# A change to a kernel

A Trainium2 kernel in raw Bass. Each change is traced through the code before it is run; then its result is given, and at the end why.

## The inputs

From the reference program:

~~~python
D_MODEL = 1024
BATCH = 1
SEQ = 256
DEPTH = 2
POOL_WIDTH = D_MODEL // 4
POOL_WINDOWS = (2, 4, 8, 16)
POOL_GROUPS = len(POOL_WINDOWS)
POOL_GROUP_DIM = POOL_WIDTH // POOL_GROUPS
CONV_WIDTH = D_MODEL // 4
CONV_K = 3
HEAD_DIM = 64
ATTN_HEADS = 8
ATTN_WIDTH = ATTN_HEADS * HEAD_DIM
ROPE_DIM = HEAD_DIM // 4
ROPE_THETA = 500000.0
MOBA_BLOCK = 256
MOBA_TOPK = 3
Q_CHUNK = 32
N_BRANCH = 3
IN_WIDTH = POOL_WIDTH + 3 * CONV_WIDTH + 3 * ATTN_WIDTH + N_BRANCH * D_MODEL
D_FF = -(-8 * D_MODEL // (3 * 256)) * 256
EPS = 1e-6
NEG = -1e30
POS_OFFSET_MAX = 1024
CHUNK = 64
Q_BLOCK = 128
MLA_HEADS = 8
DIFF_HEADS = 4
FOX_HEADS = 4
D_MIX = (MLA_HEADS + DIFF_HEADS + FOX_HEADS) * HEAD_DIM
MLA_Q_RANK = 384
MLA_KV_RANK = 256
MLA_NOPE = 64
MLA_ROPE = 32
MLA_V = HEAD_DIM
DIFF_QK = HEAD_DIM // 2
DIFF_V = HEAD_DIM
DIFF_ROT = DIFF_QK // 4
DIFF_W = DIFF_HEADS * HEAD_DIM
FOX_W = FOX_HEADS * HEAD_DIM
N_EXPERTS = 16
N_GROUPS = 4
GROUP_SIZE = N_EXPERTS // N_GROUPS
def setup_inputs(seed=0):
    out = dict(first_inputs(seed))
    for name, value in second_inputs(seed + 1).items():
        if name != "x":
            out[name + "_2"] = value
    return out
def setup_inputs(seed=0):
    import zlib
    import numpy as np
    out = dict(_drawn_inputs(seed))
    spreads = {}
    factors = {'q_norm_w': 4.896,
     'k_norm_w': 3.933,
     'mla_q_norm_g_2': 8.0,
     'mla_kv_norm_g_2': 6.269,
     'diff_lam_q1_2': 3.51,
     'diff_lam_k1_2': 6.007,
     'diff_subln_g_2': 2.831}
    for name, (base, spread) in spreads.items():
        noise = np.random.default_rng([zlib.crc32(name.encode()), seed]).standard_normal(out[name].shape)
        drawn = base * np.exp(spread * noise) if base else spread * noise
        out[name] = jnp.asarray(drawn.astype(out[name].dtype))
    for name, factor in factors.items():
        out[name] = (out[name] * factor).astype(out[name].dtype)
    return out
~~~

## The kernel

This version passes the check below. Parts that the changes do not touch are left out, as marked.

~~~python
from contextlib import ExitStack
import numpy as np
import concourse.bass as bass
from concourse import mybir
F32 = mybir.dt.float32
F32R = mybir.dt.float32r
I32 = mybir.dt.int32
ALU = mybir.AluOpType
ACT = mybir.ActivationFunctionType
AX = mybir.AxisListType
P = 128
T = 256
D = 1024
KD = D // P
NT = T // P
LAYERS = 2
COLS = 512
UNITS = 4 * COLS
RAW = 3
SPLIT = 3
EPS = 1e-6
HEADS = 8
HD = 64
ROT = 16
# ... lines 25 to 53 left out
G_LAYER = len(RING1)
# ... lines 55 to 73 left out
MH, MQ, MN = 8, 96, 64
DH, DW, DROT = 4, 32, 8
FH, FW = 4, 66
NE, FE = 16, 512
ALPHA = (2 * LAYERS) ** 0.25
CAP = 64
# ... lines 80 to 84 left out
S2_OUT = S2_UKV + 2
S2_MOE = S2_OUT + 4
# ... lines 87 to 96 stand in the diff
J2_MOE = J2_OUT + 2
# ... lines 98 to 102 left out
AJ = MH + 2 * DH + FH
JOBS = [MH + i for i in range(2 * DH)] + list(range(MH)) + [MH + 2 * DH + i for i in range(FH)]
FIRST_DIFF, FIRST_MLA, FIRST_FOX = 0, 2 * DH, 2 * DH + MH
# ... lines 106 to 116 left out
    def __init__(self, sem, per, prime=0, per2=0):
        self.sem, self.per, self.prime, self.per2 = sem, per, prime, per2
    def at(self, l, k):
        return self.sem, l * self.per + (k + self.prime)
    def at2(self, l, k):
        return self.sem, l * self.per2 + (k + self.prime + LAYERS * self.per)
# ... lines 123 to 144 left out
def constants():
    ident = np.eye(P, dtype=np.float32)
# ... lines 147 to 162 left out
    return {"c_fold": fold, "c_ident": ident, "c_mask": mask, "c_mask2": mask2, "c_tri": tri, "c_count": count.reshape(P, 2 * T),
            "c_slot": rows(np.tile(np.arange(1, CAP + 1), 2).astype(np.float32)), "c_freq": rows(freq), "c_order": rows(order), "c_lam": rows(lam)}
def program(nc, A, out):
    with ExitStack() as top:
        def sb(name, shape, dt=F32, ctx=top):
            return ctx.enter_context(nc.sbuf_tensor(name, shape, dt))
        def sem(name):
            return top.enter_context(nc.semaphore(name))
        def counted(name, per, prime=0, per2=0):
            return Count(sem(name), per, prime, per2)
        gp = top.enter_context(nc.psum_tensor("gp", [P, 2, NT, COLS], F32))
        mp = top.enter_context(nc.psum_tensor("mp", [P, 4, COLS], F32))
# ... lines 175 to 183 left out
        xt_lo = sb("xt_lo", [P, KD, T], F32R, ctx=turned)
        turned.close()
# ... lines 186 to 193 stand in the diff
        NF = (ROT + KR + DROT) // 2
# ... lines 195 to 207 left out
        one = ExitStack()
# ... lines 209 to 244 left out
        two = ExitStack()
# ... lines 246 to 251 left out
        h_lo = sb("h_lo", [P, NT, D], F32R, ctx=two)
# ... lines 253 to 257 left out
        subg = sb("subg", [P, LAYERS, HD], ctx=two)
# ... lines 259 to 265 stand in the diff
        lamt = sb("lamt", [P, 2, DW], ctx=two)
# ... lines 267 to 271 left out
        pr = sb("pr", [P, NT, IN2], ctx=two)
# ... lines 273 to 275 left out
# ... lines 276 to 282 stand in the diff
# ... lines 283 to 293 left out
        dg = sb("dg", [P, NT, NE], ctx=two)
        slots = sb("slots", [P, 2 * CAP], ctx=two)
        key = sb("key", [P, NT, NE], ctx=two)
# ... lines 297 to 306 left out
        sc2 = sb("sc2", [P, 3, 3 * P], ctx=heads)
        pt2 = sb("pt2", [P, 3 * P], ctx=heads)
# ... lines 309 to 332 stand in the diff
# ... lines 333 to 358 left out
# ... lines 359 to 371 stand in the diff
# ... lines 372 to 395 left out
# ... lines 396 to 408 stand in the diff
# ... lines 409 to 417 left out
        y_taken = counted("y_taken", 0, 0, 4)
        chosen = counted("chosen", 0, 0, 1)
        chosen_sum = counted("chosen_sum", 0, 0, 1)
# ... lines 421 to 439 stand in the diff
        v_chain = sem("v_chain")
# ... lines 441 to 478 left out
        def expert_weights(l, e, i):
            if i < 4:
                rows = A["exp_w_gate_2" if i % 2 == 0 else "exp_w_up_2"][l, e, 4 * P * (i // 2):4 * P * (i // 2 + 1), :]
# ... lines 482 to 487 left out
# ... lines 488 to 499 stand in the diff
            return S2_MOE + (EXP_UNITS - 6 + i if e == NE - 1 else 6 * e + 4 + i)
# ... lines 501 to 522 left out
        MOD_BANK = (0, 1, 0, 0, 0, 2)
        MOD_COL = (0, 0, 0, 0, KD, 0)
        bank_gu, bank_y, bank_tr, bank_xg = gp[:, 0, 0, :], gp[:, 0, 1, :], gp[:, 1, 0, :], gp[:, 1, 1, :]
# ... lines 526 to 533 stand in the diff
        def chunks_of_tile(bank):
            return bank.rearrange("p (k t) -> p k t", k=4)
# ... lines 536 to 539 left out
        def _(sp):
            sp.dma_start(ident[:, :], A["c_ident"]).then_inc(ident_in, 16)
            sp.dma_start(crows[:, :], A["c"][0].rearrange("(a p) -> a p", p=P)).then_inc(c_in, 16)
# ... lines 543 to 562 left out
            for l in range(LAYERS):
                for g, item in enumerate(RING1):
# ... lines 565 to 569 left out
                    if item[0] == "ada" and item[1] >= 6 * ADA:
                        sp.sem_inc(column_0, 1)
                        if l < LAYERS - 1:
                            load_group(item, l, g)
                        else:
                            sp.sem_inc(landed[g % RAW].sem, 16)
                    else:
                        load_group(item, l, g)
            for l in range(LAYERS):
# ... lines 579 to 587 stand in the diff
                for s in range(S2_MOE):
# ... lines 589 to 659 left out
        def _(act):
# ... lines 661 to 820 left out
            for l in range(LAYERS):
                def split(s, l=l):
                    _, units, cols = weights2(s, l)
                    part, there, _, before = ring2(s)
# ... lines 825 to 834 left out
                def take(q, dst):
                    act.wait_ge(*w_used.at2(l, job2_end(q) + 1))
                    act.activation(dst, gp[:, q % 2, 0, 0:dst.shape[-1]], ACT.Copy).then_inc(pair_free[q % 2].sem, 1)
# ... lines 838 to 841 left out
                def attend(i):
                    if turned_here(i):
                        act.wait_ge(*t2_done.at2(l, turn_of(i) + 1))
                        w = turn_width(i)
# ... lines 846 to 861 stand in the diff
# ... lines 862 to 919 left out
                for b in (1, 3):
                    act.wait_ge(*tr_done.at2(l, X2_H + b + 1))
                    act.activation(xf[:, 2 * b:2 * b + 2, :], chunks(mp[:, b, :]), ACT.Copy).then_inc(xf_act.sem, 1)
# ... lines 923 to 925 left out
                def last_use(e, i):
                    _, _, read, before = ring2(unit_at(e, i))
# ... lines 928 to 948 stand in the diff
# ... lines 949 to 951 left out
                def every_expert():
                    with act.Fori(0, NE) as e:
                        act.wait_ge(*gu_done.at2(l, e + 1))
# ... lines 955 to 961 stand in the diff
# ... lines 962 to 964 left out
                with act.Else():
# ... lines 966 to 972 stand in the diff
                    split(1, l + 1)
        @block.vector
        def _(dve):
            chain = [0]
            def link(ins, base=0):
                chain[0] += 1
# ... lines 979 to 985 stand in the diff
                dve.wait_ge(*landed[g % RAW].at(l, 16 * (g // RAW + 1)))
# ... lines 987 to 1434 left out
            for l in range(LAYERS):
# ... lines 1436 to 1458 left out
                def attend(i):
# ... lines 1460 to 1477 stand in the diff
                                dst = oa[:, t, HD * job:HD * (job + 1)]
                            elif job < MH + 2 * DH:
# ... lines 1480 to 1483 left out
# ... lines 1484 to 1490 stand in the diff
# ... lines 1491 to 1495 left out
                    dve.tensor_reduce(lame[:, :], lamt[:, :, :], AX.X, ALU.add).then_inc(lam_sum.sem, 1)
# ... lines 1497 to 1537 left out
# ... lines 1538 to 1544 stand in the diff
                    if stage == 2:
                        lk(dve.tensor_reduce(rt[:, 0:pairs].rearrange("p (t h) -> p t h", t=NT), od[:, :, :].rearrange("p t (h d) -> p t h d", d=HD), AX.X, ALU.add))
                        dve.tensor_scalar(rv[:, 0:pairs], rt[:, 0:pairs], 1.0 / HD, EPS, ALU.mult, ALU.add).then_inc(rv2_ready.sem, 1)
                    if stage == 3:
                        reciprocal_root(pairs, rs2_ready.at2(l, 2), lk)
                        lk(dve.tensor_tensor(d1h, d1h, rr[:, 0:pairs].rearrange("p (t h) -> p t h", t=NT).unsqueeze(3).broadcast_to((P, NT, DH, HD)), ALU.mult))
                        dve.tensor_tensor(d1h, d1h, subc[:, :].unsqueeze(1).unsqueeze(1).broadcast_to((P, NT, DH, HD)), ALU.mult).then_inc(oa_ready.sem, 1)
# ... lines 1552 to 1683 left out
                lk(dve.tensor_scalar(many[:, :], many[:, :], float(CAP), None, ALU.is_gt))
                dve.tensor_copy(dense_i[:, :], many[:, :]).then_inc(flag_ready.sem, 1)
# ... lines 1686 to 1724 stand in the diff
                        for j in range(2):
                            ins = dve.scalar_tensor_tensor(out=by_pairs(cen[:, t, :], j), in0=in_pairs(x[:, t, :], j), scalar=ALPHA,
                                                           in1=by_pairs(y, j), op0=ALU.mult, op1=ALU.add)
                            ins.then_inc(y_taken.sem, 1)
                    dve.wait_ge(*y_taken.at2(l, 4))
# ... lines 1730 to 1734 left out
                def every_expert():
# ... lines 1736 to 1744 left out
                    with dve.Fori(0, NE) as e:
# ... lines 1746 to 1754 left out
                        for n in range(2):
                            ys = cen[:, :, COLS * n:COLS * (n + 1)]
# ... lines 1757 to 1763 stand in the diff
# ... lines 1764 to 1773 left out
        def _(pe):
# ... lines 1775 to 1977 left out
            for l in range(LAYERS):
# ... lines 1979 to 2031 left out
                def scores(j):
                    w = job_width(JOBS[j])
# ... lines 2034 to 2058 stand in the diff
                    if turned_here(i):
# ... lines 2060 to 2064 left out
                for s in range(S2_UQ):
# ... lines 2066 to 2073 left out
                    if s == 8:
                        pe.wait_ge(*mla_ready.at2(l, 1))
                        for b in range(3):
                            turn(mp[:, b, :], pr, 2 * P * b, 2 if b < 2 else 1).then_inc(tr_done.sem, 1)
# ... lines 2078 to 2081 left out
                    attend(s - S2_UQ + 1)
# ... lines 2083 to 2089 stand in the diff
                attend(AJ + 2)
                pe.wait_ge(*ft_lo.at2(l, X2_O + 2))
                product(S2_OUT)
# ... lines 2093 to 2099 stand in the diff
                product(S2_OUT + 2, (0,)).then_inc(tile_done.sem, 1)
                product(S2_OUT + 3, (0,)).then_inc(tile_done.sem, 1)
# ... lines 2102 to 2129 left out
                for t in range(NT):
                    mm = pe.matmul(small[:, 2 * NE:3 * NE], ones[:, :], picked[:, t, :], start=t == 0, stop=t == 1)
                mm.then_inc(chosen_sum.sem, 1)
# ... lines 2133 to 2143 stand in the diff
                        part, there, read, before = ring2(unit_at(e, i + n))
                        pe.wait_ge(*there.at2(l, 16 * (before + 1)))
                        units.append((parts_of(part, 4, COLS), read))
                    for c in range(4):
                        for n, (w, read) in enumerate(units):
                            columns = slice(CAP * order[n], CAP * (order[n] + 1))
                            mm = pe.matmul(bank[columns, :], a[:, chunk0 + c, column0:column0 + CAP], w[:, c, :],
                                           start=first and c == 0, stop=last and c == 3)
# ... lines 2152 to 2158 stand in the diff
                        part, there, read, before = ring2(unit_at(e, i))
                        pe.wait_ge(*there.at2(l, 16 * (before + 1)))
                        w = parts_of(part, 2, D)
                        for c in range(2):
                            chunk = 2 * (i - 4) + c
                            for n in range(2):
                                mm = pe.matmul(bank_y[CAP * n:CAP * (n + 1), :], ag[:, CAP * chunk:CAP * (chunk + 1)], w[:, c, COLS * n:COLS * (n + 1)],
                                               start=chunk == 0, stop=chunk == 3)
# ... lines 2167 to 2207 stand in the diff
                        pe.wait_ge(*ax_ready.at2(l, e))
                        gate_up(e, 0)
# ... lines 2210 to 2215 stand in the diff
                        down(e - 1)
# ... lines 2217 to 2219 left out
                    scatter(NE - 1).then_inc(y_done.sem, 1)
                    for c in (gu_done, ab2_turned, down_done):
                        pe.sem_inc(c.sem, NE)
                def every_expert():
                    for e in range(NE):
                        pe.wait_ge(*y_added.at2(l, e + 1))
                        for i in range(6):
# ... lines 2227 to 2233 left out
                            part, there, read, before = ring2(unit_at(e, i))
# ... lines 2235 to 2248 left out
                            if i in (3, 5):
                                done = (gu_done, down_done)[i // 5]
                                mm.then_inc(done.sem, 1)
                                pe.wait_ge(*done.at2(l, e + 1))
# ... lines 2253 to 2259 stand in the diff
                dense = pe.value_load(dense_i[0:1, 0:1], min_val=0, max_val=1)
# ... lines 2261 to 2269 left out
def kernel(**inputs):
# ... lines 2271 to 2278 left out
    for name, a in arrays.items():
        A[name.removeprefix("in_")] = nc.dram_tensor(name, a.shape, mybir.dt.from_np(a.dtype), kind="ExternalInput").ap()
# ... lines 2281 to 2283 left out
~~~

## The check

Each version is built for the chip and then run in the instruction-level simulator with its race detector on. The run must end, and the outputs must be finite and agree with the reference within bounds. A version can fail by a data race, a semaphore race, a deadlock, NaN or inf, wrong values, a read of memory that it has not written, or a refusal by the build. The simulator fills memory that was never written with NaN and refuses most reads of bytes that still belong to an earlier tile.

## Change 1, to the kernel above

~~~diff
--- before.py
+++ after.py
@@ -87,10 +87,13 @@
 S2_LAYER = S2_MOE
 assert S2_MOE % SPLIT == 0 and SPLIT == RAW
 EXP_UNITS = 6 * NE
-DEEP = 4 * RAW
-TURNS = EXP_UNITS // DEEP
-assert EXP_UNITS % DEEP == 0
-GROUP = 8
+LATE = 2
+SLOTS = LATE + 4 * RAW
+def slot_uses(m):
+    return len(range(m, EXP_UNITS, SLOTS))
+GROUP = 4
+GROUPS = NE // GROUP
+PAIRS = KD // 2
 J2_UQ = IN2_JOBS
 J2_UKV = J2_UQ + 2
 J2_OUT = J2_UKV + 2
@@ -186,8 +189,12 @@
         xfs = ExitStack()
         xf = sb("xf", [P, KD, T], ctx=xfs)
         xfs.close()
-        xg_first = sb("xg_first", [P, KD, GROUP * CAP])
-        ft = sb("ft", [P, 2, 2 * T])
+        xg = sb("xg", [P, 2, KD, GROUP * CAP])
+        fts = ExitStack()
+        ft = sb("ft", [P, 2, 2 * T], ctx=fts)
+        fts.close()
+        yx_hi = sb("yx_hi", [P, COLS], F32R)
+        yx_lo = sb("yx_lo", [P, COLS], F32R)
         ident = sb("ident", [P, P])
         ones = sb("ones", [P, P])
         mask = sb("mask", [P, 3 * P])
@@ -259,7 +266,10 @@
         fbias = sb("fbias", [P, LAYERS, FH], ctx=two)
         rw = sb("rw", [P, KD, 32], ctx=two)
         fold = sb("fold", [P, NE], ctx=two)
-        lparts = sb("lparts", [P, T], ctx=two)
+        routed = ExitStack()
+        lparts = sb("lparts", [P, T], ctx=routed)
+        routed.close()
+        back = sb("back", [P, T], F32R, ctx=two)
         rbias = sb("rbias", [P, NE], ctx=two)
         cgc = sb("cgc", [P, CQ + CKV], ctx=two)
         subc = sb("subc", [P, HD], ctx=two)
@@ -276,7 +286,7 @@
         rt1 = sb("rt1", [P, NT * MH * KR], ctx=latent)
         rt2 = sb("rt2", [P, NT * MH * KR], ctx=latent)
         latent.close()
-        xg_second = sb("xg_second", [P, KD, GROUP * CAP], ctx=two)
+        raw_late = sb("raw_late", [P, LATE, UNITS], ctx=two)
         nmax2 = sb("nmax2", [P, 3, NT], ctx=two)
         rsum2 = sb("rsum2", [P, 3, NT], ctx=two)
         rinv2 = sb("rinv2", [P, 3, NT], ctx=two)
@@ -309,24 +319,25 @@
         heads.close()
         raw_more = sb("raw_more", [P, RAW, UNITS], ctx=two)
         h_hi = sb("h_hi", [P, NT, D], F32R, ctx=two)
-        pick = sb("pick", [P, NT, GROUP * CAP], F32R, ctx=two)
+        pick = sb("pick", [P, 2, NT, GROUP * CAP], F32R, ctx=two)
         two.close()
         sg2, ab2 = pr[:, :, 0:COLS], pr[:, :, COLS:2 * COLS]
-        ag, yx = pr[:, 0, COLS:COLS + 4 * CAP], pr[:, 0, D:D + COLS]
+        ag = pr[:, 0, COLS:COLS + 4 * CAP]
         gx, ax = pr[0:CAP, 1, 0:COLS], pr[0:CAP, 1, COLS:D]
-        place = pr[:, :, D + COLS:D + COLS + 2 * CAP]
-        xg = (xg_first, xg_second)
-        back = cgc[:, 0:T]
+        gate_rows = pr[:, 0, D:D + 2 * GROUP * CAP].rearrange("p (b n) -> p b n", b=2)
+        gated = pr[:, 1, D:D + NT * GROUP * CAP].rearrange("p (t n) -> p t n", t=NT)
         oa = cen
         merged = u[:, :, 3 * COLS:5 * COLS]
         o = u[:, :, 0:COLS]
         stationary = {"xt": (xt_hi, xt_lo), "bt": (bt_hi, bt_lo), "at": (at_hi, at_lo)}
-        landed = [counted(f"landed{i}", 16 * G_LAYER // RAW, 0, 16 * (S2_MOE // RAW + TURNS)) for i in range(RAW)]
-        raw_read = [counted(f"raw_read{i}", G_LAYER // RAW, 1, S2_MOE // RAW + TURNS) for i in range(RAW)]
-        landed_more = [counted(f"landed_more{i}", 0, 0, 16 * TURNS) for i in range(RAW)]
-        more_read = [counted(f"more_read{i}", 0, 1, TURNS) for i in range(RAW)]
-        landed_deep = [counted(f"landed_deep{i}", 0, 0, 16 * TURNS) for i in range(2 * RAW)]
-        deep_read = [counted(f"deep_read{i}", 0, 1, TURNS) for i in range(2 * RAW)]
+        landed = [counted(f"landed{i}", 16 * G_LAYER // RAW, 0, 16 * (S2_MOE // RAW + slot_uses(LATE + i))) for i in range(RAW)]
+        raw_read = [counted(f"raw_read{i}", G_LAYER // RAW, 1, S2_MOE // RAW + slot_uses(LATE + i)) for i in range(RAW)]
+        landed_late = [counted(f"landed_late{i}", 0, 0, 16 * slot_uses(i)) for i in range(LATE)]
+        late_read = [counted(f"late_read{i}", 0, 1, slot_uses(i)) for i in range(LATE)]
+        landed_more = [counted(f"landed_more{i}", 0, 0, 16 * slot_uses(LATE + RAW + i)) for i in range(RAW)]
+        more_read = [counted(f"more_read{i}", 0, 1, slot_uses(LATE + RAW + i)) for i in range(RAW)]
+        landed_deep = [counted(f"landed_deep{i}", 0, 0, 16 * slot_uses(LATE + 2 * RAW + i)) for i in range(2 * RAW)]
+        deep_read = [counted(f"deep_read{i}", 0, 1, slot_uses(LATE + 2 * RAW + i)) for i in range(2 * RAW)]
         hi_done = counted("hi_done", S_LAYER, 0, S2_LAYER)
         w_used = counted("w_used", S_LAYER, SPLIT, S2_LAYER)
         pair_free = [counted(f"pair_free{p}", 2 * PAIR_USES[p], 2, 2 * PAIR2_USES[p]) for p in range(2)]
@@ -359,13 +370,13 @@
         pct_done = counted("pct_done", 1)
         pct_taken = counted("pct_taken", 3)
         pads_zero = counted("pads_zero", 2)
-        s_done = counted("s_done", HEADS)
-        s_max = counted("s_max", HEADS)
-        e_done = counted("e_done", 2 * HEADS)
-        pt_done = counted("pt_done", HEADS)
-        pt_taken = counted("pt_taken", HEADS)
-        o_done = counted("o_done", HEADS)
-        o_taken = counted("o_taken", HEADS)
+        s_done = counted("s_done", HEADS, 0, AJ)
+        s_max = counted("s_max", HEADS, 0, AJ)
+        e_done = counted("e_done", 2 * HEADS, 0, 2 * AJ)
+        pt_done = counted("pt_done", HEADS, 0, AJ)
+        pt_taken = counted("pt_taken", HEADS, 0, AJ)
+        o_done = counted("o_done", HEADS, 0, AJ)
+        o_taken = counted("o_taken", HEADS, 0, AJ)
         pooled = counted("pooled", 1)
         gates_ready = counted("gates_ready", 6)
         merged_ready = counted("merged_ready", 2)
@@ -396,13 +407,6 @@
         km_ready = counted("km_ready", 0, 0, 1)
         t2_done = counted("t2_done", 0, 0, TURNED)
         t2_taken = counted("t2_taken", 0, 0, TURNED)
-        s2_done = counted("s2_done", 0, 0, AJ)
-        s2_max = counted("s2_max", 0, 0, AJ)
-        e2_done = counted("e2_done", 0, 0, 2 * AJ)
-        p2_done = counted("p2_done", 0, 0, AJ)
-        p2_taken = counted("p2_taken", 0, 0, AJ)
-        o2_done = counted("o2_done", 0, 0, AJ)
-        o2_taken = counted("o2_taken", 0, 0, AJ)
         oa_ready = counted("oa_ready", 0, 0, 1)
         logits_done = counted("logits_done", 0, 0, 1)
         rsc_ready = counted("rsc_ready", 0, 0, 1)
@@ -421,19 +425,22 @@
         flag_ready = counted("flag_ready", 0, 0, 1)
         flag_seen = sem("flag_seen")
         loads = sem("loads")
-        pick_ready = counted("pick_ready", 0, 0, NT * NE // GROUP)
-        gathered = counted("gathered", 0, 0, 2 * KD)
-        xg_dve = counted("xg_dve", 0, 0, KD // 2 + KD)
-        xg_act = counted("xg_act", 0, 0, KD // 2)
+        pick_ready = counted("pick_ready", 0, 0, NT * GROUPS)
+        gathered = counted("gathered", 0, 0, PAIRS * GROUPS)
+        xg_dve = counted("xg_dve", 0, 0, PAIRS // 2 + PAIRS * (GROUPS - 1))
+        xg_act = counted("xg_act", 0, 0, PAIRS // 2)
+        gated_ready = counted("gated_ready", 0, 0, GROUPS)
+        gates_summed = counted("gates_summed", 0, 0, GROUPS)
+        gate_rows_ready = counted("gate_rows_ready", 0, 0, GROUPS)
         hh_ready = counted("hh_ready", 0, 0, 2)
         hl_ready = counted("hl_ready", 0, 0, 2)
         silux = counted("silux", 0, 0, NE)
         ax_ready = counted("ax_ready", 0, 0, NE)
-        place_ready = counted("place_ready", 0, 0, NE)
         ax_turned = counted("ax_turned", 0, 0, NE)
         back_ready = counted("back_ready", 0, 0, NE)
         ag_ready = counted("ag_ready", 0, 0, NE)
-        yx_ready = counted("yx_ready", 0, 0, NE)
+        yx_hi_ready = counted("yx_hi_ready", 0, 0, NE)
+        yx_lo_ready = counted("yx_lo_ready", 0, 0, NE)
         y_done = counted("y_done", 0, 0, 1)
         out_done = sem("out_done")
         rows_free = sem("rows_free")
@@ -488,12 +495,17 @@
         def ring2(n):
             if n < S2_MOE:
                 return raw[:, n % RAW], landed[n % RAW], raw_read[n % RAW], n // RAW
-            turns, m = divmod(n - S2_MOE, DEEP)
+            turns, m = divmod(n - S2_MOE, SLOTS)
+            if m < LATE:
+                return raw_late[:, m], landed_late[m], late_read[m], turns
+            m -= LATE
             if m < RAW:
                 return raw[:, m], landed[m], raw_read[m], S2_MOE // RAW + turns
             if m < 2 * RAW:
                 return raw_more[:, m - RAW], landed_more[m - RAW], more_read[m - RAW], turns
             return raw_deep[:, m - 2 * RAW], landed_deep[m - 2 * RAW], deep_read[m - 2 * RAW], turns
+        def tokens_of(group, c):
+            return xg[:, group % 2, 2 * c:2 * c + 2, :].rearrange("p k n -> p (k n)")
         def unit_at(e, i):
             if i < 4:
                 return S2_MOE + (i if e == 0 else 6 * e - 2 + i)
@@ -526,8 +538,8 @@
         small = bank_tr
         turned_banks = [mp[:, b, :] for b in range(4)]
         out_banks = [gp[:, 0, 0, :], gp[:, 0, 1, :], mp[:, 2, :], mp[:, 3, :]]
-        first_banks = (bank_xg, bank_tr, bank_y, bank_gu, bank_xg, bank_tr, bank_y, bank_xg)
-        assert NE == 2 * GROUP and KD == GROUP and GROUP * CAP == COLS
+        first_banks = (bank_gu, bank_y, bank_tr, bank_xg)
+        assert PAIRS == GROUP and 2 * GROUP * CAP == COLS
         abt = sg2
         def chunks(bank):
             return bank.rearrange("p (k t) -> p k t", k=2)
@@ -579,9 +591,12 @@
                 def load(n, src):
                     part, there, read, before = ring2(n)
                     units, cols = src.shape[1:]
-                    if n == S2_MOE + RAW:
+                    if n == S2_MOE:
+                        sp.wait_ge(*km_ready.at2(l, 1))
+                        sp.wait_ge(*w_used.at2(l, S2_OUT))
+                    if n == S2_MOE + LATE + RAW:
                         sp.wait_ge(*oa_ready.at2(l, 1))
-                    if n == S2_MOE + 2 * RAW:
+                    if n == S2_MOE + LATE + 2 * RAW:
                         sp.wait_ge(*w_used.at2(l, S2_MOE))
                     sp.wait_ge(*read.at2(l, before))
                     sp.dma_start(parts_of(part, units, cols), src).then_inc(there.sem, 16)
@@ -846,16 +861,16 @@
                         act.activation(qkt[0:w, turn_of(i) % 2, :], mp[0:w, 0, :], ACT.Copy).then_inc(t2_taken.sem, 1)
                     j = i - 2
                     if 0 <= j < AJ:
-                        act.wait_ge(*s2_max.at2(l, j + 1))
+                        act.wait_ge(*s_max.at2(l, j + 1))
                         if j >= 3:
-                            act.wait_ge(*o2_taken.at2(l, j - 2))
+                            act.wait_ge(*o_taken.at2(l, j - 2))
                         for t, (a, b) in enumerate(((0, P), (P, 3 * P))):
                             act.activation(sc2[:, j % 3, a:b], sc2[:, j % 3, a:b], ACT.Exp, bias=nmax2[:, j % 3, t:t + 1],
-                                           accum_out=rsum2[:, j % 3, t:t + 1]).then_inc(e2_done.sem, 1)
+                                           accum_out=rsum2[:, j % 3, t:t + 1]).then_inc(e_done.sem, 1)
                     j = i - 3
                     if 0 <= j < AJ:
-                        act.wait_ge(*p2_done.at2(l, j + 1))
-                        act.activation(pt2[:, :], mp[:, 2, 0:3 * P], ACT.Copy).then_inc(p2_taken.sem, 1)
+                        act.wait_ge(*pt_done.at2(l, j + 1))
+                        act.activation(pt2[:, :], mp[:, 2, 0:3 * P], ACT.Copy).then_inc(pt_taken.sem, 1)
                 high_x(X2_IN)
                 for s in range(S2_UQ):
                     split(s + 2)
@@ -928,21 +943,26 @@
                     return read.at2(l, before + 1)
                 def take_turned(e):
                     act.wait_ge(*ax_turned.at2(l, e + 1))
-                    act.activation(back, bank_tr[:, T:2 * T], ACT.Copy).then_inc(back_ready.sem, 1)
-                    act.activation(ag, bank_tr[:, 0:T], ACT.Copy).then_inc(ag_ready.sem, 1)
+                    act.activation(back[:, :], bank_tr[:, T:2 * T], ACT.Copy).then_inc(back_ready.sem, 1)
+                def take_gates(group):
+                    act.wait_ge(*gates_summed.at2(l, group + 1))
+                    act.activation(gate_rows[:, group % 2, :], bank_xg[:, 0:GROUP * CAP], ACT.Copy).then_inc(gate_rows_ready.sem, 1)
                 def silu_x(e):
                     act.wait_ge(*last_use(e, 3))
                     act.activation(gx, bank_gu[CAP:2 * CAP, :], ACT.Silu).then_inc(silux.sem, 1)
                 def result(e):
                     act.wait_ge(*last_use(e, 5))
-                    act.activation(yx, bank_y, ACT.Copy).then_inc(yx_ready.sem, 1)
+                    act.activation(yx_hi[:, :], bank_y, ACT.Copy).then_inc(yx_hi_ready.sem, 1)
                 def gathered_experts():
-                    for c in range(1, KD, 2):
+                    for c in range(1, PAIRS, 2):
                         act.wait_ge(*gathered.at2(l, c + 1))
-                        act.activation(xg[0][:, c, :], first_banks[c], ACT.Copy).then_inc(xg_act.sem, 1)
+                        act.activation(tokens_of(0, c), first_banks[c], ACT.Copy).then_inc(xg_act.sem, 1)
+                    take_gates(0)
                     silu_x(0)
                     for e in range(1, NE):
                         take_turned(e - 1)
+                        if e % GROUP == 2 and e // GROUP + 1 < GROUPS:
+                            take_gates(e // GROUP + 1)
                         silu_x(e)
                         result(e - 1)
                     take_turned(NE - 1)
@@ -955,7 +975,7 @@
                         act.activation(sg2, gp[:, 0, :, :], ACT.Silu).then_inc(silu2_done.sem, 1)
                         act.wait_ge(*ab2_turned.at2(l, e + 1))
                         act.activation(abt, mp[:, 0:2, :], ACT.Copy).then_inc(abt_taken.sem, 1)
-                    for c, n in ((silux, NE), (back_ready, NE), (ag_ready, NE), (yx_ready, NE), (xg_act, KD // 2)):
+                    for c, n in ((silux, NE), (back_ready, NE), (yx_hi_ready, NE), (xg_act, PAIRS // 2), (gate_rows_ready, GROUPS)):
                         act.sem_inc(c.sem, n)
                 act.wait_ge(*flag_ready.at2(l, 1))
                 act.sem_inc(loads, 1)
@@ -966,7 +986,7 @@
                     every_expert()
                 if l < LAYERS - 1:
                     for slot_read in deep_read:
-                        act.wait_ge(*slot_read.at2(l, TURNS))
+                        act.wait_ge(*slot_read.at2(l, slot_read.per2))
                     split(0, l + 1)
                 layer_norm_root(rv2_ready.at2(l, 5))
                 if l < LAYERS - 1:
@@ -979,7 +999,7 @@
                 assert chain[0] < CHAIN
                 ins.then_inc(v_chain, 1)
                 dve.wait_ge(v_chain, base + chain[0])
-            for slot_read in more_read + deep_read:
+            for slot_read in late_read + more_read + deep_read:
                 dve.sem_inc(slot_read.sem, slot_read.prime)
             def ada(n, g, l, lk):
                 vec, i = divmod(n, ADA)
@@ -1460,18 +1480,18 @@
                     j = i - 1
                     if 0 <= j < AJ:
                         scale, m = job_operands(JOBS[j])[3:]
-                        dve.wait_ge(*s2_done.at2(l, j + 1))
+                        dve.wait_ge(*s_done.at2(l, j + 1))
                         if j >= 3:
-                            dve.wait_ge(*p2_done.at2(l, j - 2))
+                            dve.wait_ge(*pt_done.at2(l, j - 2))
                         lk(dve.scalar_tensor_tensor(out=sc2[:, j % 3, :], in0=mp[:, 1, 0:3 * P], scalar=scale,
                                                     in1=m[:, :], op0=ALU.mult, op1=ALU.add))
                         dve.tensor_reduce(nmax2[:, j % 3, 0:1], sc2[:, j % 3, 0:P], AX.X, ALU.max, negate=True)
-                        dve.tensor_reduce(nmax2[:, j % 3, 1:2], sc2[:, j % 3, P:3 * P], AX.X, ALU.max, negate=True).then_inc(s2_max.sem, 1)
+                        dve.tensor_reduce(nmax2[:, j % 3, 1:2], sc2[:, j % 3, P:3 * P], AX.X, ALU.max, negate=True).then_inc(s_max.sem, 1)
                     j = i - 4
                     if 0 <= j < AJ:
-                        dve.wait_ge(*e2_done.at2(l, 2 * j + 2))
+                        dve.wait_ge(*e_done.at2(l, 2 * j + 2))
                         lk(dve.reciprocal(rinv2[:, j % 3, :], rsum2[:, j % 3, :]))
-                        dve.wait_ge(*o2_done.at2(l, j + 1))
+                        dve.wait_ge(*o_done.at2(l, j + 1))
                         job = JOBS[j]
                         for t in range(NT):
                             if job < MH:
@@ -1484,7 +1504,7 @@
                             ins = dve.tensor_scalar(dst, mp[:, 3, HD * t:HD * (t + 1)], rinv2[:, j % 3, t:t + 1], None, ALU.mult)
                             if t == 0:
                                 lk(ins)
-                        ins.then_inc(o2_taken.sem, 1)
+                        ins.then_inc(o_taken.sem, 1)
                 def small_parameters():
                     dve.wait_ge(params2_in, PARAMS2)
                     lk(dve.tensor_copy(cgc[:, :], cg[:, l:l + 1, :].rearrange("p a n -> p (a n)")))
@@ -1538,7 +1558,7 @@
                 pairs = NT * DH
                 def difference(stage):
                     if stage == 0:
-                        dve.wait_ge(*o2_taken.at2(l, FIRST_MLA))
+                        dve.wait_ge(*o_taken.at2(l, FIRST_MLA))
                         lk(dve.scalar_tensor_tensor(out=d1, in0=od[:, :, :], scalar=nlam[:, :], in1=d1, op0=ALU.mult, op1=ALU.add))
                     if stage == 1:
                         lk(dve.tensor_tensor(od[:, :, :], d1, d1, ALU.mult))
@@ -1686,39 +1706,66 @@
                 lk(dve.tensor_tensor(key[:, :, :], small[:, 0:NT * NE].rearrange("p (t n) -> p t n", t=NT),
                                      rank[:, :, :].rearrange("p (t g) i -> p t (g i)", t=NT), ALU.mult))
                 def select(group):
-                    if group:
-                        dve.wait_ge(*gathered.at2(l, KD * group))
+                    if group >= 2:
+                        dve.wait_ge(*ax_turned.at2(l, GROUP * (group - 1)))
                     shape = (P, GROUP, CAP)
                     for t in range(NT):
-                        dve.tensor_tensor(pick[:, t, :].rearrange("p (r n) -> p r n", r=GROUP),
+                        dve.tensor_tensor(pick[:, group % 2, t, :].rearrange("p (r n) -> p r n", r=GROUP),
                                           slots[:, 0:CAP].unsqueeze(1).broadcast_to(shape),
                                           key[:, t, GROUP * group:GROUP * (group + 1)].unsqueeze(2).broadcast_to(shape),
                                           ALU.is_equal).then_inc(pick_ready.sem, 1)
+                def gate_slots(group):
+                    if group:
+                        dve.wait_ge(*gates_summed.at2(l, group))
+                    dve.wait_ge(*pick_ready.at2(l, NT * (group + 1)))
+                    shape = (P, GROUP, CAP)
+                    for t in range(NT):
+                        ins = dve.tensor_tensor(gated[:, t, :].rearrange("p (r n) -> p r n", r=GROUP),
+                                                pick[:, group % 2, t, :].bitcast(F32).rearrange("p (r n) -> p r n", r=GROUP),
+                                                dg[:, t, GROUP * group:GROUP * (group + 1)].unsqueeze(2).broadcast_to(shape), ALU.mult)
+                    ins.then_inc(gated_ready.sem, 1)
                 select(0)
-                def select_gates(e):
-                    if e:
-                        dve.wait_ge(*ax_turned.at2(l, e))
-                    for t in range(NT):
-                        ins = dve.tensor_scalar(place[:, t, :], slots[:, :], key[:, t, e:e + 1], dg[:, t, e:e + 1],
-                                                ALU.is_equal, ALU.mult)
-                    ins.then_inc(place_ready.sem, 1)
                 def take_tokens(group, c, bank):
-                    dve.wait_ge(*gathered.at2(l, KD * group + c + 1))
-                    dve.tensor_copy(xg[group][:, c, :], bank).then_inc(xg_dve.sem, 1)
+                    dve.wait_ge(*gathered.at2(l, PAIRS * group + c + 1))
+                    dve.tensor_copy(tokens_of(group, c), bank).then_inc(xg_dve.sem, 1)
                 def gate_up(e):
                     _, _, read, before = ring2(unit_at(e, 3))
                     dve.wait_ge(*read.at2(l, before + 1))
                     dve.wait_ge(*silux.at2(l, e + 1))
                     dve.tensor_tensor(ax, gx, bank_gu[0:CAP, :], ALU.mult).then_inc(ax_ready.sem, 1)
+                def gate_turned(e):
+                    dve.wait_ge(*ax_turned.at2(l, e + 1))
+                    dve.wait_ge(*gate_rows_ready.at2(l, e // GROUP + 1))
+                    r = CAP * (e % GROUP)
+                    gate = gate_rows[:, (e // GROUP) % 2, r:r + CAP].unsqueeze(1).broadcast_to((P, 4, CAP))
+                    dve.tensor_tensor(ag.rearrange("p (c n) -> p c n", c=4), bank_tr[:, 0:T].rearrange("p (c n) -> p c n", c=4),
+                                      gate, ALU.mult).then_inc(ag_ready.sem, 1)
+                def low_result(e):
+                    dve.wait_ge(*yx_hi_ready.at2(l, e + 1))
+                    dve.tensor_tensor(yx_lo[:, :], bank_y, yx_hi[:, :].bitcast(F32), ALU.subtract).then_inc(yx_lo_ready.sem, 1)
                 def gathered_experts():
-                    for c in range(0, KD, 2):
+                    for c in range(0, PAIRS, 2):
                         take_tokens(0, c, first_banks[c])
+                    gate_slots(0)
                     select(1)
-                    for e in range(NE):
-                        select_gates(e)
+                    gate_up(0)
+                    take_tokens(1, 0, bank_xg)
+                    for e in range(1, NE):
+                        if e >= 2:
+                            low_result(e - 2)
+                        gate_turned(e - 1)
+                        following = e // GROUP + 1
+                        if following < GROUPS:
+                            if e % GROUP == 0:
+                                select(following)
+                            if e % GROUP == 1:
+                                gate_slots(following)
                         gate_up(e)
-                        if e < KD:
-                            take_tokens(1, e, bank_xg)
+                        if following < GROUPS:
+                            take_tokens(following, e % GROUP, bank_xg)
+                    low_result(NE - 2)
+                    gate_turned(NE - 1)
+                    low_result(NE - 1)
                     dve.wait_ge(*y_done.at2(l, 1))
                     for t in range(NT):
                         y = mp[:, 2 * t:2 * t + 2, :].rearrange("p a n -> p (a n)")
@@ -1757,7 +1804,8 @@
                             dve.tensor_tensor(ys, ys, gp[:, n, :, :], ALU.add).then_inc(y_halves.sem, 1)
                         dve.wait_ge(*y_halves.at2(l, e * 2 + 2))
                         dve.sem_inc(y_added.sem, 1)
-                    for c, n in ((pick_ready, NT * (NE // GROUP - 1)), (xg_dve, KD // 2 + KD), (ax_ready, NE), (place_ready, NE), (y_taken, 4)):
+                    for c, n in ((pick_ready, NT * (GROUPS - 1)), (xg_dve, PAIRS // 2 + PAIRS * (GROUPS - 1)), (gated_ready, GROUPS),
+                                 (ax_ready, NE), (ag_ready, NE), (yx_lo_ready, NE), (y_taken, 4)):
                         dve.sem_inc(c.sem, n)
                 dve.wait_ge(*flag_ready.at2(l, 1))
                 dve.sem_inc(loads, 1)
@@ -2034,25 +2082,25 @@
                     r = DW * ((j - FIRST_DIFF) % TOGETHER) if FIRST_DIFF <= j < FIRST_MLA else 0
                     pe.wait_ge(*t2_taken.at2(l, turn_of(j) + 1))
                     if j:
-                        pe.wait_ge(*s2_max.at2(l, j))
+                        pe.wait_ge(*s_max.at2(l, j))
                     qk = qkt[r:r + w, turn_of(j) % 2, :]
                     pe.matmul(mp[:, 1, 0:P], qk[:, 0:P], qk[:, T:T + P], start=True, stop=True)
-                    pe.matmul(mp[:, 1, P:3 * P], qk[:, P:T], qk[:, T:2 * T], start=True, stop=True).then_inc(s2_done.sem, 1)
+                    pe.matmul(mp[:, 1, P:3 * P], qk[:, P:T], qk[:, T:2 * T], start=True, stop=True).then_inc(s_done.sem, 1)
                 def turn_p(j):
-                    pe.wait_ge(*e2_done.at2(l, 2 * j + 2))
+                    pe.wait_ge(*e_done.at2(l, 2 * j + 2))
                     if j:
-                        pe.wait_ge(*p2_taken.at2(l, j))
+                        pe.wait_ge(*pt_taken.at2(l, j))
                     for a in range(3):
                         mm = pe.transpose(mp[:, 2, P * a:P * (a + 1)], sc2[:, j % 3, P * a:P * (a + 1)], ident[:, :])
-                    mm.then_inc(p2_done.sem, 1)
+                    mm.then_inc(pt_done.sem, 1)
                 def weigh(j):
-                    pe.wait_ge(*p2_taken.at2(l, j + 1))
+                    pe.wait_ge(*pt_taken.at2(l, j + 1))
                     if j:
-                        pe.wait_ge(*o2_taken.at2(l, j))
+                        pe.wait_ge(*o_taken.at2(l, j))
                     v = job_operands(JOBS[j])[2]
                     pe.matmul(mp[:, 3, 0:HD], pt2[:, 0:P], v[:, 0, :], start=True, stop=True)
                     pe.matmul(mp[:, 3, HD:2 * HD], pt2[:, P:2 * P], v[:, 0, :], start=True, stop=False)
-                    pe.matmul(mp[:, 3, HD:2 * HD], pt2[:, 2 * P:3 * P], v[:, 1, :], start=False, stop=True).then_inc(o2_done.sem, 1)
+                    pe.matmul(mp[:, 3, HD:2 * HD], pt2[:, 2 * P:3 * P], v[:, 1, :], start=False, stop=True).then_inc(o_done.sem, 1)
                 def attend(i):
                     if 0 <= i - 1 < AJ:
                         scores(i - 1)
@@ -2083,7 +2131,7 @@
                 for i in range(BETWEEN, AJ + 1):
                     attend(i)
                 pe.wait_ge(*pair_free[0].at2(l, 10))
-                pe.wait_ge(*o2_taken.at2(l, FIRST_FOX))
+                pe.wait_ge(*o_taken.at2(l, FIRST_FOX))
                 for b in range(2):
                     turn(out_banks[b], oa, 2 * P * b).then_inc(tr_done.sem, 1)
                 attend(AJ + 1)
@@ -2093,7 +2141,7 @@
                 attend(AJ + 3)
                 product(S2_OUT + 1)
                 pe.wait_ge(*oa_ready.at2(l, 1))
-                pe.wait_ge(*o2_taken.at2(l, AJ))
+                pe.wait_ge(*o_taken.at2(l, AJ))
                 for b in range(2, 4):
                     turn(out_banks[b], oa, 2 * P * b).then_inc(tr_done.sem, 1)
                 pe.wait_ge(*ft_lo.at2(l, X2_O + 4))
@@ -2133,11 +2181,21 @@
                 def gather(group, c, bank):
                     if c == 0:
                         pe.wait_ge(*pick_ready.at2(l, NT * (group + 1)))
+                    for k in range(2):
+                        for t in range(NT):
+                            for h in (h_hi, h_lo):
+                                mm = pe.matmul(bank[:, GROUP * CAP * k:GROUP * CAP * (k + 1)], h[:, t, P * (2 * c + k):P * (2 * c + k + 1)],
+                                               pick[:, group % 2, t, :], start=t == 0 and h is h_hi, stop=t == 1 and h is h_lo)
+                    mm.then_inc(gathered.sem, 1)
+                def sum_gates(group):
+                    pe.wait_ge(*gated_ready.at2(l, group + 1))
+                    if group == 0:
+                        pe.wait_ge(*xg_act.at2(l, PAIRS // 2))
+                    else:
+                        pe.wait_ge(*xg_dve.at2(l, PAIRS // 2 + PAIRS * (group - 1) + 2))
                     for t in range(NT):
-                        for h in (h_hi, h_lo):
-                            mm = pe.matmul(bank, h[:, t, P * c:P * (c + 1)], pick[:, t, :],
-                                           start=t == 0 and h is h_hi, stop=t == 1 and h is h_lo)
-                    mm.then_inc(gathered.sem, 1)
+                        mm = pe.matmul(bank_xg[:, 0:GROUP * CAP], ones[:, :], gated[:, t, :], start=t == 0, stop=t == NT - 1)
+                    mm.then_inc(gates_summed.sem, 1)
                 def side_by_side(e, i, a, chunk0, column0, order, bank, first, last):
                     units = []
                     for n in range(2):
@@ -2152,7 +2210,7 @@
                             if c == 3:
                                 mm.then_inc(read.sem, 1)
                 def gate_up(e, half):
-                    side_by_side(e, 2 * half, xg[e // GROUP], 4 * half, CAP * (e % GROUP), (1, 0), bank_gu, half == 0, half == 1)
+                    side_by_side(e, 2 * half, xg[:, (e // GROUP) % 2], 4 * half, CAP * (e % GROUP), (1, 0), bank_gu, half == 0, half == 1)
                 def down(e):
                     pe.wait_ge(*ag_ready.at2(l, e + 1))
                     for i in range(4, 6):
@@ -2167,41 +2225,47 @@
                         mm.then_inc(read.sem, 1)
                 def turn_gathered(e):
                     pe.wait_ge(*ax_ready.at2(l, e + 1))
-                    pe.wait_ge(*place_ready.at2(l, e + 1))
+                    r = CAP * (e % GROUP)
                     for t in range(NT):
-                        pe.transpose(bank_tr[:, T + P * t:T + P * (t + 1)], place[:, t, :], ident[:, :])
+                        chosen_twice = pick[:, (e // GROUP) % 2, t, r:r + CAP].bitcast(F32).unsqueeze(1).broadcast_to((P, 2, CAP))
+                        pe.transpose(bank_tr[:, T + P * t:T + P * (t + 1)], chosen_twice, ident[:, :])
                     for c in range(4):
                         mm = pe.transpose(bank_tr[:, CAP * c:CAP * (c + 1)], ax[:, P * c:P * (c + 1)], ident[0:CAP, 0:CAP])
                     mm.then_inc(ax_turned.sem, 1)
                 def scatter(e):
-                    pe.wait_ge(*yx_ready.at2(l, e + 1))
+                    pe.wait_ge(*yx_hi_ready.at2(l, e + 1))
+                    pe.wait_ge(*yx_lo_ready.at2(l, e + 1))
                     pe.wait_ge(*back_ready.at2(l, e + 1))
                     for t in range(NT):
-                        for half in range(2):
-                            rows = slice(CAP * half, CAP * (half + 1))
-                            mm = pe.matmul(mp[:, 2 * t + half, :], back[rows, P * t:P * (t + 1)], yx[rows, :], start=e == 0, stop=e == NE - 1)
+                        for y in (yx_hi, yx_lo):
+                            for half in range(2):
+                                rows = slice(CAP * half, CAP * (half + 1))
+                                mm = pe.matmul(mp[:, 2 * t + half, :], back[rows, P * t:P * (t + 1)], y[rows, :],
+                                               start=e == 0 and y is yx_hi, stop=e == NE - 1 and y is yx_lo)
                     return mm
                 def tokens_ready(e, half):
                     if e == 0:
-                        pe.wait_ge(*xg_act.at2(l, 2 * half + 2))
-                        pe.wait_ge(*xg_dve.at2(l, 2 * half + 2))
-                    if e == GROUP:
-                        pe.wait_ge(*xg_dve.at2(l, 4 * half + 8))
+                        pe.wait_ge(*xg_act.at2(l, half + 1))
+                        pe.wait_ge(*xg_dve.at2(l, half + 1))
+                    elif e % GROUP == 0:
+                        pe.wait_ge(*xg_dve.at2(l, PAIRS // 2 + PAIRS * (e // GROUP - 1) + 2 * half + 2))
                 def next_group(e):
-                    if e < KD:
-                        pe.wait_ge(*xg_dve.at2(l, KD // 2 + e))
-                        gather(1, e, bank_xg)
+                    group, c = e // GROUP + 1, e % GROUP
+                    if group < GROUPS:
+                        if c or group > 1:
+                            pe.wait_ge(*xg_dve.at2(l, PAIRS // 2 + PAIRS * (group - 1) + c))
+                        if c in (0, 2):
+                            pe.wait_ge(*gate_rows_ready.at2(l, group if c == 0 else group + 1))
+                        gather(group, c, bank_xg)
                 def gathered_experts():
                     pe.wait_ge(*hl_ready.at2(l, NT))
-                    for c in range(KD):
-                        if c >= 4:
-                            before = first_banks[:c].index(first_banks[c]) if c < 7 else 4
-                            taken = xg_act if before % 2 else xg_dve
-                            pe.wait_ge(*taken.at2(l, before // 2 + 1))
+                    for c in range(PAIRS):
                         gather(0, c, first_banks[c])
-                    for half in range(2):
-                        tokens_ready(0, half)
-                        gate_up(0, half)
+                    tokens_ready(0, 0)
+                    gate_up(0, 0)
+                    sum_gates(0)
+                    tokens_ready(0, 1)
+                    gate_up(0, 1)
                     next_group(0)
                     for e in range(1, NE):
                         tokens_ready(e, 0)
@@ -2210,6 +2274,8 @@
                         if e >= 2:
                             scatter(e - 2)
                         turn_gathered(e - 1)
+                        if e % GROUP == 2 and e // GROUP + 1 < GROUPS:
+                            sum_gates(e // GROUP + 1)
                         tokens_ready(e, 1)
                         gate_up(e, 1)
                         next_group(e)
@@ -2253,7 +2319,7 @@
                                 pe.sem_inc(read.sem, 1)
                             else:
                                 mm.then_inc(read.sem, 1)
-                    for c, n in ((gathered, 2 * KD), (ax_turned, NE), (y_done, 1)):
+                    for c, n in ((gathered, PAIRS * GROUPS), (gates_summed, GROUPS), (ax_turned, NE), (y_done, 1)):
                         pe.sem_inc(c.sem, n)
                 pe.wait_ge(*flag_ready.at2(l, 1))
                 pe.sem_inc(loads, 1)
~~~

### Trace

1. Hunks in order.
- Ring constants: `LATE = 2`, `SLOTS = 14`, `slot_uses`, `GROUP = 4`, `GROUPS = 4`, `PAIRS = 4`.
- SBUF: `xg` replaces `xg_first`; `ft` shares bytes with `yx_hi`/`yx_lo`; `lparts` with `back`; `raw_late` takes `xg_second`'s place; `pick` gains two buffers; `gated` and `gate_rows` are views of `pr`.
- Semaphores: ring counts; the `s2_*` family folds into `s_*`; gate and result counts are new.
- `ring2`, `first_banks` and the `load` waits change.
- Act: `take_turned` loses the `ag` copy; `take_gates` is new.
- DVE: `gate_slots`, `gate_turned`, `low_result` are new; `select_gates` goes.
- PE: paired `gather`, `sum_gates`, a broadcast transpose in `turn_gathered`, a hi/lo `scatter`.
- `every_expert` bulk increments follow.

2. Sizes. `xg` is 2·8·256·4 = 16384 bytes, as `xg_first` was. `raw_late` is 2·2048·4 = 16384, as `xg_second` was. `pick` stays 4096. `yx_hi` plus `yx_lo` is 4096, exactly `ft`; `back` equals `lparts` at 1024. In `pr`, the new views end at column 1536, below the old `place` end of 1664. No growth.

3. Ring. There are 96 units over 14 slots: m = 0..11 get 7 uses, 12 and 13 get 6. `ring2` subtracts `LATE`, then maps m to raw, more and deep; the semaphore arguments (`LATE + i`, `LATE + RAW + i`, `LATE + 2 * RAW + i`) match. The prime comes from `for slot_read in late_read + more_read + deep_read`. Act's final wait uses `slot_read.per2`, 7 or 6 per slot. The counts close.

4. Is `raw_late` filled too early? Its DMA waits for `km_ready` and `w_used.at2(l, S2_OUT)`. SP has by then issued every load below `S2_MOE`, so that wait adds no cycle. The last accesses of the latent buffers beneath it are left out, so nothing is charged here.

5. Folded semaphores. `at2` adds `LAYERS * per`, so phase two starts at 16 for `s_done` and 32 for `e_done`, provided phase one increments exactly `per` times a layer. Phase one is left out. The number of semaphores is unchanged: nine removed, nine added.

6. Gather. `first_banks` are gu, y, tr, xg for c = 0..3. In one bank, k=0 completes before k=1 issues `start`. The PSUM page of the Trainium skill says such a start clears bits, not data, so the first half survives. Act takes y and xg, DVE gu and tr. `tokens_ready(0, 0)` needs one of each: pairs 0 and 1, chunks 0..3. `tokens_ready(4, 1)` needs `xg_dve` 2+0+2+2 = 6, all of group 1. The last group reaches 14, matching the per-layer count.

7. `bank_xg` hand-over. `sum_gates(0)` waits for `xg_act` 2. Act's copy gives `gate_rows_ready` 1, which `next_group(0)` awaits. At e=2, `sum_gates(1)` waits for `xg_dve` 4, then `gather(1, 2)` waits for `gate_rows_ready` 2. At e=4, `gather(2, 0)` waits for `xg_dve` 6. PE, DVE and Act take strict turns.

8. Double buffers. `select(2)` at e=4 rewrites `pick[0]` after `ax_turned` 4, the last transpose of group 0. `gate_slots(1)` waits for `gates_summed` 1. `take_gates(2)` rewrites `gate_rows[0]` after `gates_summed` 3, which needs `gated_ready` 3, issued by DVE at e=5 after `gate_turned(4)`. These close.

9. Results. `scatter(e-2)` waits for hi, lo and back, so `down(e-1)` overwrites `bank_y` only after both readers. `low_result` waits for `yx_hi_ready`, so Act and DVE read `bank_y` one after the other. `yx_hi` is rewritten after `down(e-1)`, which follows `scatter(e-2)` in PE order. Each `mp` bank gets one start, at e=0 with `yx_hi`.

10. Algebra. `ones` times `gated` puts each slot's gate in all partitions; `gate_turned` scales each transposed activation column by it. `down` is linear, so the unscaled `back` suffices. Operand concern: `chosen_twice` is a [128, 2, 64] broadcast going to a [128, 128] output. The Trainium skill does not say that the builder accepts this shape; no printed line refuses it.

11. `bank_tr` now has two readers. PE's `turn_gathered(e-1)` ends in `mm.then_inc(ax_turned.sem, 1)`. Act runs `act.wait_ge(*ax_turned.at2(l, e + 1))` and copies `bank_tr[:, T:2 * T]`. DVE runs `dve.wait_ge(*ax_turned.at2(l, e + 1))` and multiplies from `bank_tr[:, 0:T]`. Does anything else order the two? DVE's other wait is `gate_rows_ready.at2(l, e // GROUP + 1)`, satisfied long before: for expert 0 it needs 1, which Act gave before `silu_x(0)`. DVE does not wait for `back_ready`, and Act does not wait for `ag_ready`.

12. With numbers: at loop e=1, PE raises `ax_turned` to 1. Act, past `silu_x(0)`, is waiting there; DVE, once `take_tokens(1, 0, bank_xg)` is done, waits on the same value. Both then read 256 columns of one 2 KiB bank in all four quadrants. At e=5, `gate_turned(4)` needs `gate_rows_ready` 2, given at e=2; again no order. At the end, `take_turned(15)` and `gate_turned(15)` meet in the same way. The PSUM page states that ScalarE-read with VectorE-read on one bank and quadrant collides even on disjoint columns, returns wrong data and is not arbitrated. The earlier code had both copies on Act, in queue order; moving `ag` removed that ordering.

13. Does a later wait repair it? `scatter(e-1)` awaits `back_ready` and `down(e-1)` awaits `ag_ready`; those protect `bank_tr` from PE's next write only. The readers remain unordered against each other.

14. The other branch. DVE adds `pick_ready` 6 to the 2 from `select(0)`, and `xg_dve` 14; Act adds `xg_act` 2 and `gate_rows_ready` 4; PE adds `gathered` 16 and `gates_summed` 4. All match the declared per-layer counts.

15. Weighing. Rings, double buffers, counts and algebra close; no wait cycle appears. The fault found is the unordered Act and DVE access to `bank_tr`, present for every expert in the gathered path. The broadcast transpose and the early `raw_late` fill are weaker doubts. The forecast is a PSUM bank conflict, with the reservation that both accesses are reads of disjoint columns, which the detector may let pass.

Verdict before the run: it fails with a data race (chance of passing: 47 in 100).

### Result

The version was refused by the build.

~~~text
AssertionError: matmul: the stationary operand (lhsT) lowers to [[1024, 128], [0, 2], [1, 64]], which must be a [K, M] pattern with exactly one free dimension (got 3 dims including the partition dim); slice or rearrange lhsT so its free dims merge (the compiler back end: "RHS AP can only have one free dimension")
  line 1821, in program: @block.tensor
  line 2328, in _: gathered_experts()
  line 2276, in gathered_experts: turn_gathered(e - 1)
  line 2231, in turn_gathered: pe.transpose(bank_tr[:, T + P * t:T + P * (t + 1)], chosen_twice, ident[:, :])
~~~

## Trying a fix

The build refuses `chosen_twice`, the shape that step 10 only doubted. `pe.transpose` takes it as lhsT, and the slice of `pick` with `broadcast_to((P, 2, CAP))` lowers to [[1024, 128], [0, 2], [1, 64]]: 128 partitions, a repeat of step 0 and 64 slots. A step of 0 cannot merge with the 64, so two free dimensions remain where one is allowed. A repair must still fill both halves of `back`, since `scatter` reads rows 0:64 and 64:128. Two plain products with `ident`, in the output form `side_by_side` uses, supply them without a doubled tile. The refusal also hides step 11's fault: Act and DVE read `bank_tr` unordered, a collision by the Trainium skill's PSUM page; `gate_turned` must wait for `back_ready`.

~~~diff
--- before.py
+++ after.py
@@ -1737,4 +1737,5 @@
                     dve.wait_ge(*ax_turned.at2(l, e + 1))
                     dve.wait_ge(*gate_rows_ready.at2(l, e // GROUP + 1))
+                    dve.wait_ge(*back_ready.at2(l, e + 1))
                     r = CAP * (e % GROUP)
                     gate = gate_rows[:, (e // GROUP) % 2, r:r + CAP].unsqueeze(1).broadcast_to((P, 4, CAP))
@@ -2228,6 +2229,8 @@
                     r = CAP * (e % GROUP)
                     for t in range(NT):
-                        chosen_twice = pick[:, (e // GROUP) % 2, t, r:r + CAP].bitcast(F32).unsqueeze(1).broadcast_to((P, 2, CAP))
-                        pe.transpose(bank_tr[:, T + P * t:T + P * (t + 1)], chosen_twice, ident[:, :])
+                        chosen_slots = pick[:, (e // GROUP) % 2, t, r:r + CAP].bitcast(F32)
+                        for half in range(2):
+                            pe.matmul(bank_tr[CAP * half:CAP * (half + 1), T + P * t:T + P * (t + 1)], chosen_slots, ident[:, :],
+                                      start=True, stop=True)
                     for c in range(4):
                         mm = pe.transpose(bank_tr[:, CAP * c:CAP * (c + 1)], ax[:, P * c:P * (c + 1)], ident[0:CAP, 0:CAP])
~~~

Each stationary operand is now [128, 64] with one free dimension, and products of zeros and ones with `ident` are exact. Every product starts afresh, and no sum is open in `bank_tr`. The new wait closes no cycle: Act gives `back_ready` from `ax_turned` alone, before it awaits DVE. No count or space changes. The chief risk is a fault behind the refusal, likely in the early `raw_late` fill or the folded counts, which rest partly on lines left out. Chance of passing: 77 in 100.

The patched version passed the check.

The run confirms that the build takes both products and that the outputs agree; the patched version was not run on a chip. It cures the refusal. The `back_ready` wait was not tested alone, and no message showed the check objecting without it. Also, "must wait for `back_ready`" is too strong: `take_turned` could wait for `ag_ready` instead. The reason given for no cycle was too short: `ax_turned` itself follows DVE's `ax_ready`, so `back_ready` does rest on DVE. No cycle closes because every DVE step that it rests on stands before the same expert's `gate_turned` in DVE order. Given up are the doubled transpose and the overlap of two reads. The forecast's doubts guessed at left-out lines.

## Why change 1 failed

The build's message gives the deciding rule: a stationary operand is a [K, M] pattern with exactly one free dimension. Before the change, `select_gates` wrote the doubled selection out in `place`, from `slots` of width `2 * CAP`. Its transposed operand `place[:, t, :]` was then one run of 128 elements, with no repeat. The change dropped that stored copy and asked the access pattern to do the doubling.

On a chip. The build refuses this version, so no program exists and nothing reaches a chip.

The trace in hindsight. Step 10 had the line in hand, asked only whether its shape would be accepted, and let it go because no printed line refused it. Writing out the [step, count] pairs would have shown the two free dims.

Steps 11 to 13 found another fault, which the code bears out: Act and DVE, both released by `ax_turned`, read `bank_tr` unordered, and the PSUM page names such a pair of reads as a collision. The refusal came first, so no run shows whether the check objects to it; the patched version orders the two. Step 15 called the broadcast transpose a weaker doubt and forecast the collision, though a refusal by the build comes before any run.

To carry over. When a change gives a TensorE transpose or matmul a new stationary operand, such as one made by `unsqueeze` and `broadcast_to`, write out its [step, count] pairs and check that the free dims merge into one.
